# A change to a kernel

A Trainium2 kernel in Tile. Each change is traced through the code before it is run; then its result is given, and at the end why.

## The inputs

From the reference program:

~~~python
D_MODEL = 1024
BATCH = 1
SEQ = 1024
DEPTH = 1
MIX_A = D_MODEL // 2
MIX_B = D_MODEL - MIX_A
CHUNK = 128
A_GROUPS = 4
A_GROUP_DIM = MIX_A // A_GROUPS
B_HEAD_DIM = 64
B_HEADS = MIX_B // B_HEAD_DIM
LORA_W = 64
LORA_A = 64
LORA_G = 160
RWKV_COLS = 3 * MIX_B + LORA_W + LORA_A + LORA_G
IN_COLS = 2 * MIX_A + RWKV_COLS
FFN_HIDDEN = ((8 * D_MODEL + 3 * 256 - 1) // (3 * 256)) * 256
ALPHA = (2 * DEPTH) ** 0.25
BETA = (8 * DEPTH) ** -0.25
LN_EPS = 1e-5
GN_EPS = 64e-5
kernel_name = "hybrid_gmlp_rwkv7_deepnorm_adaln"
_drawn_inputs = setup_inputs
def setup_inputs(seed: int = 0) -> dict:
    key = jax.random.key(seed)
    ks = jax.random.split(key, 32)
    L, D = DEPTH, D_MODEL
    f32 = jnp.float32
    nrm = lambda k, shape, s: jax.random.normal(k, shape, f32) * s
    return {
        "x": nrm(ks[0], (BATCH, SEQ, D), 1.0),
        "c": nrm(ks[1], (BATCH, D), 1.0),
        "emb_ln_g": 1.0 + nrm(ks[2], (D,), 0.05),
        "emb_ln_b": nrm(ks[3], (D,), 0.02),
        "w_ada": nrm(ks[4], (L, D, 6 * D), 0.5 * D ** -0.5),
        "b_ada": nrm(ks[5], (L, 6 * D), 0.02),
        "w_in": nrm(ks[6], (L, D, IN_COLS), D ** -0.5),
        "mu_shift": jax.random.uniform(ks[7], (L, RWKV_COLS), f32),
        "sg_ln_g": 1.0 + nrm(ks[8], (L, MIX_A), 0.05),
        "sg_ln_b": nrm(ks[9], (L, MIX_A), 0.02),
        "w_s": nrm(ks[10], (L, A_GROUPS, CHUNK, CHUNK), CHUNK ** -0.5),
        "b_s": 1.0 + nrm(ks[11], (L, A_GROUPS, CHUNK), 0.1),
        "w0": jax.random.uniform(ks[12], (L, MIX_B), f32, -6.0, 1.0),
        "w_up": nrm(ks[13], (L, LORA_W, MIX_B), LORA_W ** -0.5),
        "a0": nrm(ks[14], (L, MIX_B), 0.1),
        "a_up": nrm(ks[15], (L, LORA_A, MIX_B), LORA_A ** -0.5),
        "g_up": nrm(ks[16], (L, LORA_G, MIX_B), LORA_G ** -0.5),
        "k_k": 0.85 + nrm(ks[17], (L, MIX_B), 0.05),
        "k_a": 1.0 + nrm(ks[18], (L, MIX_B), 0.05),
        "r_k": nrm(ks[19], (L, B_HEADS, B_HEAD_DIM), 0.1),
        "lnx_g": 1.0 + nrm(ks[20], (L, MIX_B), 0.05),
        "lnx_b": nrm(ks[21], (L, MIX_B), 0.02),
        "w_out": nrm(ks[22], (L, D, D), BETA * D ** -0.5),
        "ln1_g": 1.0 + nrm(ks[23], (L, D), 0.05),
        "ln1_b": nrm(ks[24], (L, D), 0.02),
        "w_ffn_in": nrm(ks[25], (L, D, 2 * FFN_HIDDEN), D ** -0.5),
        "w_ffn_out": nrm(ks[26], (L, FFN_HIDDEN, D), BETA * FFN_HIDDEN ** -0.5),
        "ln2_g": 1.0 + nrm(ks[27], (L, D), 0.05),
        "ln2_b": nrm(ks[28], (L, D), 0.02),
    }
def setup_inputs(seed=0):
    import zlib
    import numpy as np
    out = dict(_drawn_inputs(seed))
    spreads = {}
    factors = {'emb_ln_b': 2.949,
     'b_ada': 4.681,
     'sg_ln_g': 29.054,
     'sg_ln_b': 64.0,
     'b_s': 6.948,
     'w_up': 8.0,
     'a0': 8.0,
     'a_up': 2.76,
     'k_k': 61.137,
     'k_a': 8.0,
     'r_k': 3.532,
     'lnx_g': 28.231,
     'lnx_b': 64.0,
     'ln1_b': 2.848,
     'ln2_b': 2.741}
    for name, (base, spread) in spreads.items():
        noise = np.random.default_rng([zlib.crc32(name.encode()), seed]).standard_normal(out[name].shape)
        drawn = base * np.exp(spread * noise) if base else spread * noise
        out[name] = __import__('jax').numpy.asarray(drawn.astype(out[name].dtype))
    for name, factor in factors.items():
        out[name] = (out[name] * factor).astype(out[name].dtype)
    return out
~~~

## The kernel

This version passes the check below. Parts that the changes do not touch are left out, as marked.

~~~python
import math
from contextlib import ExitStack
import concourse.bass as bass
import concourse.tile as tile
from concourse import mybir
from concourse.masks import make_identity
from concourse._compat import with_exitstack
F32 = mybir.dt.float32
F32R = mybir.dt.float32r
F16 = mybir.dt.float16
AF = mybir.ActivationFunctionType
ALU = mybir.AluOpType
PSUM = bass.MemoryType.PSUM
DRAM = bass.MemoryType.DRAM
P = 128
S = 1024
D = 1024
NK = D // P
MIX = 512
FFN = 2816
NF = FFN // P
NH = NF // 2
# ... lines 23 to 28 left out
LAG = 24
# ... lines 30 to 35 left out
NZ = 7
MIXN = 3
FILLM = 6
WABUF = 4
XBUF = 14
NA = 1
NBB = 2
HRI = 1
WLV = (0,)
NM = 3
# ... lines 46 to 51 stand in the diff
GDEL = 7
TP2 = 7
TP3 = 8
E0 = 1
E1 = 2
E2 = 1
E3 = 1
EB = 0
H2V = (0, 1, 2, 3)
A1G = (0, 2)
# ... lines 62 to 70 left out
W4, W5 = 8, 4
# ... lines 72 to 74 left out
def kernel_body(ctx, tc, inp, out, dbg=None):
    nc = tc.nc
    dbg = dbg or {}
    V, A, G, T = nc.vector, nc.scalar, nc.gpsimd, nc.tensor
# ... lines 79 to 82 left out
    def f(ap):
        return ap.bitcast(F32)
    const = ctx.enter_context(tc.tile_pool(name="const", bufs=1))
    dram = ctx.enter_context(tc.tile_pool(name="dram", bufs=1, space=DRAM))
    wp = ctx.enter_context(tc.tile_pool(name="wp", bufs=5))
    psA = ctx.enter_context(tc.tile_pool(name="psA", bufs=3, space=PSUM))
    psR = ctx.enter_context(tc.tile_pool(name="psR", bufs=5, space=PSUM))
# ... lines 90 to 94 left out
    ca = actx.enter_context(tc.tile_pool(name="ca", bufs=1))
# ... lines 96 to 101 left out
    def cst(shape, name, pool=None, dt=F32):
        return (pool or const).tile(shape, dt, tag=name, name=name)
# ... lines 104 to 111 left out
    with tc.using_default_side("right"):
        hp = hctx.enter_context(tc.tile_pool(name="hp", bufs=1))
    hh = hp.tile([P, NK, S], F32R, tag="hh", name="hh")
    hl = hp.tile([P, NK, S], F32R, tag="hl", name="hl")
    ra = actx.enter_context(tc.tile_pool(name="ra", bufs=1))
    lora = ra.tile([P, S], F32, tag="lora", name="lora")
    wup = ra.tile([P, MIX], F32, tag="wup", name="wup")
    rkv = actx.enter_context(tc.tile_pool(name="rkv", bufs=NZ))
    sctx = ExitStack()
    st = sctx.enter_context(tc.tile_pool(name="st", bufs=1))
    xs = []
    for t in range(8):
# ... lines 124 to 126 left out
        xs.append(x)
# ... lines 128 to 137 left out
    vecs += [("g1", inp["ln1_g"][0]), ("b1", inp["ln1_b"][0]), ("mu", inp["mu_shift"][0][0:1792]),
# ... lines 139 to 142 left out
    for i, (n, ap) in enumerate(vecs):
        if len(ap.shape) == 2:
            r, w = ap.shape
            src = ap
        elif ap.shape[0] % P == 0:
            r, w = ap.shape[0] // P, P
            src = ap.rearrange("(r w) -> r w", w=w)
        else:
            r, w = 1, ap.shape[0]
            src = ap.rearrange("(r w) -> r w", w=w)
# ... lines 153 to 156 left out
        loads.append((stg[nrow:nrow + r, o:o + w], src))
# ... lines 158 to 165 left out
    s1c, b1c, s2c, b2c = (cst([P, NK], n) for n in ("s1c", "b1c", "s2c", "b2c"))
# ... lines 167 to 169 left out
    def ln_stats(pool, src, n, eps, rstd, nmean, tag):
        st = pool.tile([P, n // 512, 6], F32, tag=tag + "st", name=tag + "st")
        for i in range(n // 512):
            V.bn_stats(out=st[:, i, :], in_=src[:, i * 512:(i + 1) * 512])
        mv = pool.tile([P, 2], F32, tag=tag + "mv", name=tag + "mv")
        V.bn_aggr(out=mv, in_=st)
        ve = pool.tile([P, 1], F32, tag=tag + "ve", name=tag + "ve")
        V.tensor_scalar(out=ve, in0=mv[:, 1:2], scalar1=eps, scalar2=None, op0=ALU.add)
        i = G.tensor_tensor(out=rstd, in0=ve, in1=nhalf[:, 0:1], op=ALU.pow)
        return i, V.scalar_tensor_tensor(out=nmean, in0=mv[:, 0:1], scalar=-1.0, in1=rstd, op0=ALU.mult, op1=ALU.mult)
    def wload(src, n):
        wr = wp.tile([P, NK, n], F32, tag="w", name="wr")
        nc.sync.dma_start(wr, src.rearrange("(k p) n -> p k n", p=P))
        return wr
    def wsplit(wr, eng=V, alloc=None):
        shape = [int(s) for s in wr.shape]
        alloc = alloc or (lambda name: wp.tile(shape, F32R, tag="w", name=name))
        wh = alloc("wh")
        A.activation(wh, wr, AF.Copy)
        wl = alloc("wl")
        eng.tensor_tensor(out=wl, in0=wr, in1=f(wh), op=ALU.subtract)
        return wh, wl
    def mm_ws(w, xh, xl, m, alloc, name="mm", res=None):
        wh, wl = w
        res = [] if res is None else res
        for hf in range(2):
            cs = slice(hf * 512, hf * 512 + 512)
            ps = alloc(name)
            res.append(ps)
            for k in range(NK):
                T.matmul(ps[0:m, :], wh[:, k, 0:m], xh[:, k, cs], start=(k == 0), stop=False)
                T.matmul(ps[0:m, :], wh[:, k, 0:m], xl[:, k, cs], start=False, stop=False)
                T.matmul(ps[0:m, :], wl[:, k, 0:m], xh[:, k, cs], start=False, stop=(k == NK - 1))
# ... lines 203 to 212 left out
    def ada(b, pool):
        acc = pool.tile([P, 1024], F32, tag="acc", name="acc", bufs=2)
        for k in range(NK):
# ... lines 216 to 232 left out
        o = slice(4 * b, 4 * b + 4)
        V.scalar_tensor_tensor(out=s1c[:, o], in0=m[:, 1, :], scalar=1.0, in1=cl("eg", 4 * b, 4), op0=ALU.add, op1=ALU.mult)
        V.scalar_tensor_tensor(out=b1c[:, o], in0=m[:, 1, :], scalar=1.0, in1=cl("eb", 4 * b, 4), op0=ALU.add, op1=ALU.mult)
        V.tensor_tensor(out=b1c[:, o], in0=b1c[:, o], in1=m[:, 0, :], op=ALU.add)
    with sctx:
# ... lines 238 to 241 left out
        A.activation(csl, ct, AF.Tanh, scale=0.5)
        V.tensor_scalar(out=csl, in0=csl, scalar1=0.5, scalar2=0.5, op0=ALU.mult, op1=ALU.add)
        V.tensor_tensor(out=csl, in0=csl, in1=ct, op=ALU.mult)
        def hrs(hf):
# ... lines 246 to 249 left out
            for k in range(NK):
# ... lines 251 to 253 left out
                if k % 4:
                    A.activation(hr[hf][k // 2][:, k % 2, :], pt, AF.Copy)
# ... lines 256 to 259 left out
        inx = lambda name: st.tile([P, NK, P], F32R, tag="x", name=name, bufs=XBUF)
        mods = [ada(b, st) for b in range(2)]
        for k in range(NK):
            if k == 4:
                wfirst.append((wload(w_in[:, 2560:2688], P), P))
            next(mods[0])
            for dst, src in loads[0:NSML]:
                nc.sync.dma_start(dst, src)
# ... lines 268 to 278 left out
        wfirst.append((wload(w_in[:, 2688:2816], P), P))
        wr = wp.tile([P, NK, 96], F32, tag="w", name="wr")
        for i in range(3):
            nc.sync.dma_start(wr[:, :, 32 * i:32 * i + 32], w_in[:, 2816:2848].rearrange("(k p) n -> p k n", p=P))
        wfirst.append((wr, 96))
        wfirst = [(wsplit(w, V if i in WLV else G, None if i else inx), m) for i, (w, m) in enumerate(wfirst)]
        pfirst = [[None, None] for _ in range(3)]
        def some(i, hf, k0, k1):
# ... lines 287 to 289 left out
            cs, ps = slice(hf * 512, hf * 512 + 512), pfirst[i][hf][0:m, :]
            for k in range(k0, k1):
                T.matmul(ps, wh[:, k, 0:m], hh[:, k, cs], start=(k == 0), stop=False)
                T.matmul(ps, wh[:, k, 0:m], hl[:, k, cs], start=False, stop=False)
                T.matmul(ps, wl[:, k, 0:m], hh[:, k, cs], start=False, stop=(k == NK - 1))
        def makeh(b, hf, g=None, n0=0):
            for k in range(4 * b, 4 * b + 4):
                cs, hk = slice(hf * 512, hf * 512 + 512), hr[hf][k // 2][:, k % 2, :]
                A.activation(hh[:, k, cs], hk, AF.Identity, bias=b1c[:, k:k + 1], scale=s1c[:, k:k + 1])
                late = [G.tensor_scalar(out=hk, in0=hk, scalar1=s1c[:, k:k + 1], scalar2=b1c[:, k:k + 1],
                                        op0=ALU.mult, op1=ALU.add),
                        (G if k % 4 == HLG else V).tensor_tensor(out=hl[:, k, cs], in0=hk, in1=f(hh)[:, k, cs], op=ALU.subtract)]
                if g and k % 4 >= n0:
                    tc.keep_in_program_order(late[1])
                    next(g, None)
            return late
        drain(mods[0])
        makeh(0, 0, mods[1], NA)
        for i in range(4):
            if i == HRI:
                hrs(1)
                for _ in range(NM):
# ... lines 312 to 319 left out
        for hf in range(2):
            late = makeh(1, hf)
            for i in range(3):
                some(i, hf, 4, NK)
        G.tensor_scalar(out=omu, in0=cl("mu", 0, 15), scalar1=-1.0, scalar2=1.0, op0=ALU.mult, op1=ALU.add)
# ... lines 325 to 328 left out
        for i in late:
            masks.enter_context(tc.issue_after(i.ins if hasattr(i, 'ins') else i))
        with masks:
# ... lines 332 to 349 left out
            for h0 in (0, 64):
                hs = slice(h0, h0 + 64)
# ... lines 352 to 374 left out
            for e in range(2):
                G.tensor_copy(msk2[:, e, :], msk)
                pp = slice(64 * e, 64 * e + 64)
# ... lines 378 to 387 left out
        def sx(shape, name, dt=F32):
            return st.tile(shape, dt, tag="x", name=name, bufs=XBUF)
# ... lines 390 to 395 left out
        def shift(pp, z0, z1, m, mi):
            mu, om = cl("mu", mi), omu[:, mi:mi + 1]
            bd = rkv.tile([P, 1], F32, tag="bd", name="bd", bufs=2)
            A.activation(bd[0:m], pp[0][0:m, 511:512], AF.Copy, scale=mu[0:m])
            for ps, z in ((pp[0], z0), (pp[1], z1)):
                A.activation(z[0:m, :], ps[0:m, :], AF.Copy, scale=om[0:m])
# ... lines 402 to 411 left out
        for z, w in ((gda, S), (gua, MIX)):
            hi, lo = sx([P, w], "ghi", F32R), sx([P, w], "glo", F32R)
            A.activation(hi, z, AF.Copy)
            V.tensor_tensor(out=lo, in0=z, in1=f(hi), op=ALU.subtract)
            parts.append((hi, lo))
        for z, w, rs in ((gdb, S, slice(32, 64)), (gub, MIX, slice(64, 96))):
            r3 = sx([96, w], "gr3", F32R)
            A.activation(r3, z, AF.Copy)
            V.tensor_tensor(out=r3[rs], in0=z[rs], in1=f(r3)[rs], op=ALU.subtract)
            parts.append(r3)
        (gdh, gdl), (guh, gul), gd3, gu3 = parts
        for q in range(4):
            for hf in range(2):
                ts, qs = slice(hf * 512, hf * 512 + 512), slice(q * P, (q + 1) * P)
# ... lines 426 to 431 left out
                A.activation(go, pg, AF.Copy)
# ... lines 433 to 435 left out
        G.affine_select(out=wsr, in_=wsr, pattern=[[0, 4], [-1, P]], compare_op=ALU.is_ge, fill=0.0,
                        base=0, channel_multiplier=1)
# ... lines 438 to 452 left out
        V.tensor_scalar(out=cgd, in0=cgd, scalar1=0.5, scalar2=None, op0=ALU.mult)
# ... lines 454 to 457 left out
    rw = mctx.enter_context(tc.tile_pool(name="rw", bufs=1))
# ... lines 459 to 461 left out
    def rt(n, tag, name=None, shape=None, bufs=None, dt=F32):
        return rw.tile(shape or [P, n], dt, tag=tag, name=name or tag, bufs=bufs)
    def proj(q, res):
        for i, nm in enumerate("rkv"):
# ... lines 466 to 470 left out
            res.append((z0, z1))
# ... lines 472 to 474 left out
    def rwkv(q, hf, zr, zk, zv, carry):
        def rs(shape, tag, name=None, dt=F32, bufs=2):
            return rw.tile(shape, dt, tag=tag, name=name or tag, bufs=bufs)
        ts = slice(hf * 512, hf * 512 + 512)
        r, k, v = zr[hf], zk[hf], zv[hf]
        qs = slice(q * P, (q + 1) * P)
# ... lines 481 to 483 left out
        A.activation(sq, k, AF.Square, scale=cl("k_k", q))
        ps = pst("pw")
        T.matmul(ps, wup[0:64, qs], lora[0:64, ts], start=True, stop=True)
        u = rt(512, "t1", "u")
        A.activation(u, ps, AF.Tanh, bias=hw0[:, q:q + 1], scale=0.5)
        G.tensor_scalar(out=u, in0=u, scalar1=1.0, scalar2=None, op0=ALU.add)
        cg = rt(512, "t2", "cg")
        for i in (0, 256):
            V.tensor_tensor_scan(cg[:, i:i + 256], smask, u[:, i:i + 256], 0.0, ALU.mult, ALU.add)
        Pp = rt(0, "Pp", shape=[P, 8, C + 1])
# ... lines 494 to 496 left out
        A.activation(Pi, cg, AF.Exp, scale=0.5 * KAPPA)
        pC = rt(8, "pC", bufs=2)
        V.tensor_copy(pC, Pp[:, :, C])
        for _ in range(E0):
# ... lines 501 to 505 left out
        V.tensor_scalar(out=n8, in0=ps[:, 0:8], scalar1=1e-24, scalar2=None, op0=ALU.max)
        G.tensor_tensor(out=n8, in0=n8, in1=nhalf[:, 0:8], op=ALU.pow)
        nb = rt(0, "t3", "nb", shape=[P, 4, P])
        A.activation(nb.rearrange("p t (h j) -> p (t h) j", h=2), n8.unsqueeze(2).to_broadcast([P, 8, C]), AF.Copy)
# ... lines 510 to 512 left out
        A.activation(a2, ps, AF.Tanh, bias=ha0[:, q:q + 1], scale=0.5)
        for _ in range(E1):
# ... lines 515 to 519 left out
        G.tensor_scalar(out=a3, in0=a2, scalar1=0.5, scalar2=0.5, op0=ALU.mult, op1=ALU.add)
        kn = rt(512, "t2", "kn")
        V.scalar_tensor_tensor(out=kn, in0=k, scalar=cl("k_k", q), in1=ps, op0=ALU.mult, op1=ALU.mult)
        yield
        AR = rs([P, 2, 8, C], "AR")
        V.scalar_tensor_tensor(out=AR[:, 0, :, :], in0=c8(kn), scalar=-1.0, in1=Pp[:, :, 0:C],
                               op0=ALU.mult, op1=ALU.mult)
        V.tensor_tensor(out=AR[:, 1, :, :], in0=c8(r), in1=Pp[:, :, 1:C + 1], op=ALU.mult)
        BK = rt(0, "BK", shape=[P, 4, 4, C])
        Bv, Kv = BK[:, :, 0:4:3, :], BK[:, :, 1:3, :]
        V.tensor_tensor(out=kn, in0=kn, in1=Pi, op=ALU.mult)
        V.tensor_tensor(out=Bv, in0=c42(kn), in1=c42(a3), op=ALU.mult)
        yield
        G.tensor_scalar(out=a2, in0=a2, scalar1=hka[:, q:q + 1], scalar2=oka[:, q:q + 1], op0=ALU.mult, op1=ALU.add)
        kf = rt(512, "t1", "kf")
        G.tensor_tensor(out=kf, in0=k, in1=a2, op=ALU.mult)
        V.tensor_tensor(out=Kv, in0=c42(kf), in1=c42(Pi), op=ALU.mult)
        rk = rt(512, "t2", "rk")
        V.scalar_tensor_tensor(out=rk, in0=r, scalar=cl("r_k", q), in1=kf, op0=ALU.mult, op1=ALU.mult)
# ... lines 539 to 547 left out
        AW = rt(0, "AW", shape=[P, 4, 2, P])
        SB = rs([P, 4, 2, 2, 3 * C], "SB")
        UV = rs([P, 4, 2, 2, C], "UV")
        half = [(slice(0, 64), slice(64, 128)), (slice(64, 128), slice(0, 64))]
# ... lines 552 to 571 left out
        for tp in range(2):
# ... lines 573 to 577 left out
            A.activation(SB[:, 2 * tp:2 * tp + 2, :, :, P:P + C].rearrange("p t e h j -> p (t e) h j"),
                         ps.rearrange("p (t h j) -> p t h j", t=4, h=2), AF.Copy)
# ... lines 580 to 587 left out
        for e in range(2):
            kp = half[e][1]
            A.activation(UV[kp, :, e, :, :], ps[kp, :].rearrange("p (t h j) -> p t h j", t=4, h=2), AF.Copy)
        yield
        def each(fn):
            for t in range(4):
                for h in range(2):
                    for p in range(2):
                        fn(slice(p * 64, p * 64 + 64), t, h)
# ... lines 597 to 609 left out
        for e, (pp, _) in enumerate(half):
            A.activation(T1[pp, :, :, e * C:e * C + C], SB[pp, :, e, :, 0:C], AF.Copy)
        for e, (pp, _) in enumerate(half):
            V.tensor_tensor(out=T2[pp, :, :, e * C:e * C + C], in0=SB[pp, :, e, :, 0:C],
                            in1=T1[pp, :, :, e * C:e * C + C], op=ALU.subtract)
# ... lines 615 to 623 left out
        V.tensor_tensor(out=v8(Y), in0=ps.rearrange("p (x j) -> p x j", j=C), in1=bc(lm[1], 8, C), op=ALU.mult)
        G.tensor_tensor(out=v8(Y), in0=v8(Y), in1=bc(i16, 8, C), op=ALU.add)
        Z = v16("Z")
        for e, (pp, _) in enumerate(half):
            G.tensor_tensor(out=Z[pp], in0=T1[pp, :, :, e * C:e * C + C],
                            in1=lmT[pp].unsqueeze(1).unsqueeze(1).to_broadcast([C, 4, 2, C]), op=ALU.mult)
        G.tensor_tensor(out=v8(Z), in0=v8(Z), in1=bc(i16, 8, C), op=ALU.add)
# ... lines 631 to 647 left out
        G.tensor_tensor(out=v8(Ym), in0=v8(Y), in1=bc(i16, 8, C), op=ALU.subtract)
# ... lines 649 to 656 left out
        V.scalar_tensor_tensor(out=v8(E), in0=v8(Ym), scalar=-TS, in1=ps.rearrange("p (x j) -> p x j", j=C),
                               op0=ALU.mult, op1=ALU.add)
# ... lines 659 to 662 left out
        A.activation(W, ps4(ps), AF.Copy, scale=1.0 / TS)
# ... lines 664 to 672 left out
        V.scalar_tensor_tensor(out=v8(Z), in0=ps2.rearrange("p (x j) -> p x j", j=C), scalar=1.0 / TS, in1=v8(Z16),
                               op0=ALU.mult, op1=ALU.add)
# ... lines 675 to 681 left out
        A.activation(AW[:, :, :, C:P], o, AF.Copy)
        yield
        AU = rt(0, "AU", shape=[P, 4, 2, C])
        for tp in range(2):
            ps = pst("au")
            p4 = ps.rearrange("p (t h w) -> p t h w", t=2, h=2)
            ts2 = slice(2 * tp, 2 * tp + 2)
            for t in range(2):
                for h in range(2):
                    for pp, _ in half:
                        T.matmul(p4[pp, t, h, :], Z[pp, 2 * tp + t, h, :], AW[pp, 2 * tp + t, h, :], start=True, stop=True)
            A.activation(AU[:, ts2, :, :], p4[:, :, :, 0:C], AF.Copy)
            for e, (pp, _) in enumerate(half):
# ... lines 695 to 702 left out
        for e, (pp, _) in enumerate(half):
# ... lines 704 to 718 left out
        for _ in hstep(ps, lambda t, e, h: SB[:, t, e, h, P:P + C], lambda t, e, h: UV[:, t, e, h, :]):
            pass
        V.tensor_tensor(out=Hc.rearrange("p t e j -> p (t e) j"), in0=c64(ps),
                        in1=pC.unsqueeze(2).to_broadcast([P, 8, C]), op=ALU.mult)
# ... lines 723 to 726 left out
        ST = rt(0, "ST", shape=[P, 9, C])
# ... lines 728 to 732 left out
        for c in range(8):
# ... lines 734 to 738 left out
            for h in range(2):
                hs = slice(h * 64, h * 64 + 64)
# ... lines 741 to 746 left out
        ysb = rt(512, "t1", "ysb")
        A.activation(ysb, yp, AF.Copy)
        yq = pst("ys")
# ... lines 750 to 752 left out
        for c in range(first, 8):
            for h in range(2):
                hs = slice(h * 64, h * 64 + 64)
                T.matmul(oy[hs, c, :], ST[hs, c, :], RH[hs, c, :], start=True, stop=True)
        V.tensor_tensor(out=ysb, in0=ysb, in1=yq, op=ALU.add)
        sq = rt(512, "t3", "ysq")
        A.activation(sq, ysb, AF.Square)
        for _ in range(E2):
# ... lines 761 to 766 left out
        V.tensor_scalar(out=g8, in0=ps[:, 0:8], scalar1=GN_EPS, scalar2=None, op0=ALU.add)
        G.tensor_tensor(out=g8, in0=g8, in1=nhalf[:, 0:8], op=ALU.pow)
        nb = rt(0, "t3", "nb", shape=[P, 4, P])
        A.activation(nb.rearrange("p t (h j) -> p (t h) j", h=2), g8.unsqueeze(2).to_broadcast([P, 8, C]), AF.Copy)
        for _ in range(E3):
# ... lines 772 to 775 left out
        V.scalar_tensor_tensor(out=ysb, in0=ysb, scalar=cl("lxg", q), in1=ps, op0=ALU.mult, op1=ALU.mult)
        V.scalar_tensor_tensor(out=ysb, in0=ysb, scalar=cl("lxb", q), in1=bn, op0=ALU.add, op1=ALU.add)
        V.tensor_tensor(out=ysb, in0=ysb, in1=gg, op=ALU.mult)
# ... lines 779 to 781 left out
        A.activation(s, ps, AF.Square, scale=GELU_B)
        V.scalar_tensor_tensor(out=s, in0=s, scalar=1.0, in1=ps, op0=ALU.add, op1=ALU.mult)
        A.activation(s, s, AF.Tanh, scale=GELU_A)
        V.scalar_tensor_tensor(out=dst, in0=s, scalar=1.0, in1=ps, op0=ALU.add, op1=ALU.mult)
    def projg(c0):
        res = []
        pp = yield from mm_ws(wsplit(wload(w_in[:, c0:c0 + P], P)), hh, hl, P, pmm)
        for ps in pp:
            z = gm.tile([P, 512], F32, tag="gz", name="gz", bufs=2)
            gelu2(ps, z)
            res.append(z)
        return res
    def late(c0, tail, side=iter(())):
        run = None
        for g in range(4):
            gen, i, zz = projg(c0 + g * P), 0, None
            while True:
                try:
                    w = next(gen)
                except StopIteration as e:
                    zz = e.value
                    break
                yield w
                i += 1
                if g == 3 and i >= SD0 and i % 2 == 0:
                    w = next(side, None)
                    if w:
                        yield w
                if run and i >= GDEL and next(run, None) is not None:
                    yield 1
            if run:
                yield from run
            run = tail(g, zz)
        yield from run
    def gmlp_v():
        def tail(g, zz):
            for tp in range(2):
# ... lines 819 to 822 left out
                A.activation(vs, ps.rearrange("p (t d) -> p t d", t=4), AF.Copy)
# ... lines 824 to 827 left out
        yield from late(512, tail)
        for t in range(8):
            V.bn_aggr(out=vmv[:, t, :], in_=vst[:, t, :, :])
        V.tensor_scalar(out=vrs, in0=vmv[:, :, 1], scalar1=4.0 * LN_EPS, scalar2=None, op0=ALU.add)
        G.tensor_tensor(out=vrs, in0=vrs, in1=nhalf[:, 0:8], op=ALU.pow)
        V.scalar_tensor_tensor(out=vnm, in0=vmv[:, :, 0], scalar=-1.0, in1=vrs, op0=ALU.mult, op1=ALU.mult)
    def gmlp_u():
        def tail(g, zz):
            ws = gm.tile([P, 2, P], F32, tag="ws", name="ws")
            nc.sync.dma_start(ws, w_dram[:, g, :, :])
            for tp in range(2):
# ... lines 839 to 844 left out
                ps = pst("sg")
# ... lines 846 to 854 left out
        yield from late(0, tail, out_a())
    def modrest():
        for j in range(16, 48, 2):
            acc = gm.tile([P, 256], F32, tag="acc", name="acc")
            for k in range(0, NK, 4):
# ... lines 860 to 872 left out
        V.scalar_tensor_tensor(out=s2c, in0=modc[:, 32:40], scalar=1.0, in1=cl("g1", 0, 8), op0=ALU.add, op1=ALU.mult)
        V.scalar_tensor_tensor(out=b2c, in0=modc[:, 32:40], scalar=1.0, in1=cl("b1", 0, 8), op0=ALU.add, op1=ALU.mult)
        V.tensor_tensor(out=b2c, in0=b2c, in1=modc[:, 24:32], op=ALU.add)
# ... lines 876 to 885 left out
    def out_w(k):
        if not gt1:
            gt1.append(wp.tile([P, D], F32, tag="w", name="gt1"))
# ... lines 889 to 891 left out
        V.tensor_tensor(out=wr, in0=wr, in1=gt1[0], op=ALU.mult)
        w2 = wr.rearrange("p (n w) -> p n w", n=2)
        A.activation(outk(hh, k), w2, AF.Copy)
        V.tensor_tensor(out=outk(hl, k), in0=w2, in1=f(outk(hh, k)), op=ALU.subtract)
    def out_a():
# ... lines 897 to 899 left out
        m0.append(mixout(0))
        next(m0[0])
    def out_b():
        for i, k in enumerate(KO[4:]):
            out_w(k)
            yield OY
            for _ in range(MB[i]):
                yield next(m0[0])
    def mixout(t, wide=None):
        tsl = slice(t * P, (t + 1) * P)
        src = y_dram[:, tsl].rearrange("(k p) t -> p k t", p=P)
        if wide:
            yh, yl, raw = wide
            ya, yr = raw[:, 0:4, :], raw[:, 4:8, :]
        elif t > 3:
            yh, yl = (bl[0].tile([P, NK, P], F32R, tag=n, name=n) for n in ("yh", "yl"))
            ya, yr = (bl[0].tile([P, 4, P], F32, tag="yr", name="yr") for _ in range(2))
        else:
            ya, yr = (rkv.tile([P, 4, P], F32, tag="z", name="yr") for _ in range(2))
            yh, yl = ([rkv.tile([P, 4, P], F32R, tag="z", name=n) for _ in range(2)] for n in ("yh", "yl"))
        def rows(y, k0, k1):
            return y[:, k0:k1, :] if t > 3 else y[k0 // 4][:, k0 % 4:(k1 - 1) % 4 + 1, :]
        def part(k0, k1, yr):
            nc.sync.dma_start(yr, src[:, k0:k1, :])
            A.activation(rows(yh, k0, k1), yr, AF.Copy)
            V.tensor_tensor(out=rows(yl, k0, k1), in0=yr, in1=f(rows(yh, k0, k1)), op=ALU.subtract)
        if t:
            part(0, 4, ya)
        else:
            part(0, 3, ya[:, 0:3, :])
        part(4, NK - 1, yr[:, 0:3, :])
# ... lines 931 to 933 left out
        for n, i in [(n, i) for kr in ((0, 4), (4, 6), (6, 7), (7, 8)) for n in range(2) for i in range(*kr)]:
            k = KO[i]
            if k == 3 and n == 0 and t == 0:
                part(3, 4, ya[:, 3:4, :])
            if k == NK - 1 and n == 0:
                part(NK - 1, NK, yr[:, 3:4, :])
# ... lines 940 to 944 left out
            T.matmul(ps, rows(yl, k, k + 1)[:, 0, :], outk(hh, k)[:, n, :], start=False, stop=(k == NK - 1))
# ... lines 946 to 953 left out
    def skip(t, x, ag, ab, second):
        nc.sync.dma_start(x, inp["x"][0, t * P:(t + 1) * P, :])
        tc.keep_in_program_order(A.activation(x, x, AF.Identity, bias=nma[:, t:t + 1], scale=rsa[:, t:t + 1]))
        for n, e in ((0, G), (1, second)):
            ns = slice(n * 512, n * 512 + 512)
            tc.keep_in_program_order(e.tensor_tensor(out=x[:, ns], in0=x[:, ns], in1=ag[:, ns], op=ALU.mult))
            e.tensor_tensor(out=x[:, ns], in0=x[:, ns], in1=ab[:, ns], op=ALU.add)
    def norm1(pool, t, x, sk, mo):
        for n in range(2):
            ns = slice(n * 512, n * 512 + 512)
# ... lines 964 to 966 left out
        A.activation(x, x, AF.Identity, bias=rr[:, 1:2], scale=rr[:, 0:1])
        nc.sync.dma_start(x1_dram[t * P:(t + 1) * P, :], x)
    def mixfirst():
# ... lines 970 to 976 left out
        nxt = m0[0]
        for t in range(4):
# ... lines 979 to 981 left out
            cur = nxt
            for _ in range(MP if t else 2):
# ... lines 984 to 987 left out
            if t < 3:
                nxt = mixout(t + 1)
                next(nxt)
            pss = yield from cur
            norm1(rw, t, r, sk[t], pss)
            early.append(r)
# ... lines 994 to 996 left out
        with tc.using_default_side("right"):
            bl.append(wctx.enter_context(tc.tile_pool(name="bl", bufs=1)))
        m4.append(mixout(4))
        for _ in range(2 * NK - 2):
            yield next(m4[0])
    def mix(a, b, n):
        i = 0
        for w in a:
            yield w
            i += 1
            if i % n == 0:
                w = next(b, None)
                if w is not None:
# ... lines 1010 to 1014 left out
    z = [[] for _ in range(4)]
    carry = [rt(C, "carry", f"carry{q}", bufs=2) for q in range(4)]
    batch = lambda b: rwkv(b // 2, b % 2, *z[b // 2], carry[b // 2])
    class Fill:
# ... lines 1019 to 1028 left out
        def rest(self):
            while self.gens:
                drain(self.gens.pop(0))
            self.got = 0
# ... lines 1033 to 1040 left out
    gm = gmx.enter_context(tc.tile_pool(name="gm", bufs=1))
# ... lines 1042 to 1046 left out
    live, nxt, age, rnd = [], 0, LAG, 0
    started = 0
    while live or nxt < 8:
        if nxt < 8 and len(live) < 2 and (not live or age >= (LAGL if nxt == 7 else LAG)):
            if nxt % 2 == 0 and nxt:
                pj.rest()
            live.append(batch(nxt))
            nxt += 1
            age = 0
        if nxt % 2 == 1 and nxt < 7 and age == PJ0:
            pj = Fill(proj(nxt // 2 + 1, z[nxt // 2 + 1]))
        done = nxt == 8 and not pj.gens and not fill.gens
# ... lines 1059 to 1061 left out
        if nxt == 8 and len(live) == 1 and started < 2:
            pj.rest()
            fill.rest()
            if not started:
                fill = Fill(out_b())
                fill.rest()
            started = 2
            fill = Fill(mixfirst())
        live = [g for g in live if step(g)]
        age += 1
        rnd += 1
        busy = bool(pj.gens)
        pj.give(FILLP)
        fill.give(FILLM if started == 2 else FILL3 if nxt >= 7 else FILL if busy else FILL2)
    fill.rest()
    mctx.close()
    actx.close()
    dump("y", y_dram); dump("modc", modc)
    fctx = ExitStack()
# ... lines 1081 to 1086 stand in the diff
    pinned = []
    def pin(ins):
# ... lines 1089 to 1096 stand in the diff
        return t
    w_fi = inp["w_ffn_in"][0]
    w_fo = inp["w_ffn_out"][0]
    O1, O2, O3, O4, O22, OS1, OS2 = 0, 4, 0, 4, 8, 12, 16
    order = [kk + NH * i for kk in range(NH) for i in range(2)]
    QA11, QA12, QS1, QS2, QA22, QS3, QS4 = range(7)
    class Col:
# ... lines 1104 to 1110 stand in the diff
            return wload(w_fi[:, o + self.m * P:o + (self.m + 1) * P], P)
        def prod(self, ps, w, h, l, o, more=False):
            for k in range(4):
                ks = slice(k * P, (k + 1) * P)
                T.matmul(ps, w[:, 0, ks], h[:, o + k, :], start=k == 0 and not more, stop=False, skip_group_check=more)
                T.matmul(ps, w[:, 0, ks], l[:, o + k, :], start=False, stop=False, skip_group_check=more)
                T.matmul(ps, w[:, 1, ks], h[:, o + k, :], start=False, stop=k == 3, skip_group_check=more)
            return ps
        def first(self):
            self.started = True
            self.p1 = self.prod(pmm("p1"), self.w1 or comb(self.g0, "wc"), a1h, a1l, O1)
        def first_out(self):
# ... lines 1123 to 1128 stand in the diff
            pin(V.tensor_tensor(out=self.sg, in0=self.p2, in1=self.s1, op=ALU.add))
            pin(A.activation(self.sg, self.sg, AF.Silu))
        def sums(self):
            wu = self.wu or self.load(FFN)
            self.u0, self.u1 = wu[:, 0:4, :], wu[:, 4:8, :]
            self.t1 = tsum(self.u0, self.g0)
# ... lines 1135 to 1166 stand in the diff
                nxt.sums()
            self.prod(b, w3, a2h, a2l, O4, True)
            add(u4, e, u4)
            if nxt and not nxt.started:
                nxt.split1()
            self.prod(e, w4n, a2h, a2l, O22, True)
            add(s1, b, s1)
            pin(G.tensor_tensor(out=s1, in0=s1, in1=self.sg, op=ALU.mult))
            self.f0 = s1
            if nxt:
                nxt.split6()
            add(u2, e, u2)
            pin(A.activation(u2, u2, AF.Silu))
            pin(G.tensor_tensor(out=u4, in0=u4, in1=u2, op=ALU.mult))
            self.f1 = u4
# ... lines 1182 to 1189 stand in the diff
        next(m5)
        rowload(ag, "emb_ln_g")
# ... lines 1192 to 1200 stand in the diff
                for k in range(4):
                    T.transpose(pt[:, k * P:(k + 1) * P], x[:, (4 * kh + k) * P:(4 * kh + k + 1) * P], ident)
                for k in range(4):
                    kk = 4 * kh + k
                    if kh and t in H2V:
                        V.tensor_scalar(out=r[:, kk, :], in0=pt[:, k * P:(k + 1) * P], scalar1=s2c[:, kk:kk + 1],
                                        scalar2=b2c[:, kk:kk + 1], op0=ALU.mult, op1=ALU.add)
                    else:
                        A.activation(r[:, kk, :], pt[:, k * P:(k + 1) * P], AF.Identity, bias=b2c[:, kk:kk + 1],
                                     scale=s2c[:, kk:kk + 1])
            if t < 4:
                tsl = slice(t * P, (t + 1) * P)
                A.activation(a1h[:, :, tsl], r, AF.Copy)
                (G if t in A1G else V).tensor_tensor(out=a1l[:, :, tsl], in0=r, in1=f(a1h)[:, :, tsl], op=ALU.subtract)
# ... lines 1215 to 1222 stand in the diff
        nxt, feats = m4[0], 0
        for t in range(4):
            cur, nxt = nxt, (mixout(t + 5, ys[t // 2] if t % 2 == 0 else None) if t else m5) if t < 3 else None
            skip(t + 4, xs[t], ag, ab, V)
            for _ in range(2):
                if t:
                    steps(cur, 5)
                if feats < 2 * t and feats < t + 3:
                    feat(feats, early[feats] if feats < 4 else xs[feats - 4])
                    feats += 1
            pss = drain(cur)
            if t and nxt:
                next(nxt)
            norm1(bp, t + 4, xs[t], xs[t], pss)
        cs = [Col(m) for m in order[0:NCOL]]
        for c in cs[0:2]:
            c.first()
        for t in range(feats, 8):
            if t == TP2:
                cs[0].second()
            if t == TP3:
                cs[1].second(pst)
# ... lines 1245 to 1247 left out
    dump("x1", x1_dram)
    with tc.using_default_side("right"):
        aq = fi.enter_context(tc.tile_pool(name="aq", bufs=1))
    a2h, a2l = (aq.tile([P, 20, 512], F32R, tag=n, name=n) for n in ("a2h", "a2l"))
    ft = fi.enter_context(tc.tile_pool(name="ft", bufs=1))
    def tmp(name):
        return ft.tile([P, 512], F32, tag="tmp", name=name, bufs=8)
    def tsum(a, b):
        t = ft.tile([P, 4, P], F32, tag="ts", name="ts", bufs=4)
        pin(G.tensor_tensor(out=t, in0=a, in1=b, op=ALU.subtract))
# ... lines 1258 to 1285 stand in the diff
        pin(A.activation(t[:, 0, :], src, AF.Copy))
# ... lines 1287 to 1300 stand in the diff
        yield
        sub(lo.f0, lo.f0, lo.f1)
        yield
        put(QS3, kk, lo.f0)
    def upper(kk, lo, c):
        put(QA12, kk, c.f0)
        put(QA22, kk, c.f1)
        yield
        pin(V.tensor_tensor(out=lo.f1, in0=lo.f1, in1=c.f1, op=ALU.add))
        put(QS1, kk, lo.f1)
        sub(c.f1, c.f1, lo.f0)
        put(QS2, kk, c.f1)
# ... lines 1313 to 1333 stand in the diff
            lo = c
            tails.append(lower(m % NH, lo))
        else:
            tails.append(upper(m % NH, lo, c))
    while tails:
        hook()
    pinned.clear()
    fr, wr = (wp.tile([P, 2, 512], F32, tag="w", name=n) for n in ("fr", "wr"))
    nc.scalar.dma_start(fr, q_dram[QA11][0].rearrange("k p n -> p k n"))
    nc.scalar.dma_start(wr, w_fo[0:2 * P, 0:512].rearrange("(k p) n -> p k n", p=P))
    ahead = [(split2(wp, "w", fr[:, i, :], "fs"), split2(wp, "w", wr[:, i, :], "ws")) for i in range(2)]
    fi.close()
    with ExitStack() as octx:
        ob = octx.enter_context(tc.tile_pool(name="ob", bufs=1))
        B11 = ob.tile([P, NH, 512], F32, tag="b11", name="b11")
        ring = octx.enter_context(tc.tile_pool(name="ring", bufs=6))
        op = octx.enter_context(tc.tile_pool(name="op", bufs=1))
        B12, B21, B22 = (op.tile([P, NH, 512], F32, tag=n, name=n) for n in ("b12", "b21", "b22"))
        half = lambda n: slice(n * 512, n * 512 + 512)
# ... lines 1353 to 1361 left out
        def product(q, w, pss, more=False, pre=None, tail=0, done=None, every=2, ahead=(), dq=nc.sync):
            last = []
            def mm(t, kk, fs, ws):
                ts = slice(t * P, (t + 1) * P)
# ... lines 1366 to 1369 left out
            for kk in range(NH):
# ... lines 1371 to 1377 left out
                else:
# ... lines 1379 to 1381 left out
                    else:
# ... lines 1383 to 1387 left out
                        fs = split2(ring, "s", fr[:, kk - k0, :], "fs")
                    if kk == NH - tail:
                        wt = ob.tile([P, 5, 2, 512], F32R, tag="b11", name="wt")
                    ws = split2(ring, "s", w[:, kk, :], "ws", wt[:, kk - NH + tail] if kk >= NH - tail else None)
                if kk >= NH - tail:
                    last.append((kk, fs, ws))
# ... lines 1394 to 1401 left out
            for t in range(4):
                for x in last:
                    mm(t, *x)
                if not tail:
                    pending.append((1 + every * t, done(t, pss[t])))
# ... lines 1407 to 1413 left out
        def add(e, o, a, b, op=ALU.add):
            tc.keep_in_program_order(e.tensor_tensor(out=o, in0=a, in1=b, op=op))
        def norm2(t):
# ... lines 1417 to 1425 left out
            if t == 7:
                for n in range(2):
                    V.scalar_tensor_tensor(out=r2[:, half(n)], in0=r2[:, half(n)], scalar=mv[:, 0:1], in1=lg[:, half(n)],
                                           op0=ALU.subtract, op1=ALU.mult)
            else:
                G.tensor_tensor(out=nm, in0=nm, in1=rr, op=ALU.mult)
                for _ in range(NWAIT):
# ... lines 1433 to 1446 left out
        def rows(*l):
            for dst, src in l:
                nc.sync.dma_start(dst, src.unsqueeze(0).to_broadcast([P, D]))
        wfo(B11, 0, 0, 2, 4, nc.scalar)
        diff = lambda o, a, b, k: add(V, o[:, k, :], a[:, k, :], b[:, k, :], ALU.subtract)
        s1 = stile("s1")
# ... lines 1453 to 1457 left out
        def gated(t, n, src, out=None):
            out = temp() if out is None else out
            add(V, out, src, gt2[:, half(n)], ALU.mult)
            yield
            add(V, R[t][:, half(n)], R[t][:, half(n)], out)
        def copied(dst):
            def done(t, ps):
                A.activation(dst[:, t, :], ps, AF.Copy)
# ... lines 1466 to 1490 left out
        product(QA11, B11, psa, pre=pre1, ahead=ahead, dq=nc.scalar, done=copied(s1))
        def pre5(k):
            diff(B11, B12, B11, k)
            chunks(k, B21, 1, 0)
            if k == 3:
                A.activation(gab, gab, AF.Copy, scale=ALPHA)
            if k > 3 and k % 2 == 0:
                pending.append((0, skip2(k // 2 - 2)))
        product(QS1, B11, psb, pre=pre5, done=copied(s5))
        def pre2(k):
            if k in (0, 2, 4):
                wfo(B22, 1, 1, 2 * k, min(2 * k + 4, NH))
            if k < 8 and k % 2 == 0:
                pending.append((0, skip2(4 + k // 2)))
# ... lines 1505 to 1513 left out
        def done6(t, ps):
            u = u4[:, t, :]
            add(V, u, ps, s1[:, t, :])
            yield
            x = s5[:, t, :]
            add(V, x, u, x, ALU.subtract)
# ... lines 1520 to 1542 left out
        def done3(t, ps):
            u = s1[:, t, :]
# ... lines 1545 to 1564 left out
def kernel(**inputs):
# ... lines 1566 to 1572 left out
    for name in _INS:
        a = _np.ascontiguousarray(inputs[name])
        arrays[f"in_{name}_dram"] = a
        args[name] = nc.dram_tensor(f"in_{name}_dram", a.shape, _mybir.dt.from_np(a.dtype), kind="ExternalInput").ap()
    outs = []
    for i, (shape, dtype) in enumerate(_OUTS):
        dt = _mybir.dt.from_np(_np.dtype(dtype))
        outs.append(nc.dram_tensor(f"out_{i}_dram", shape, dt, kind="ExternalOutput").ap())
# ... lines 1581 to 1584 left out
~~~

## The check

Each version is built for the chip and then run in the instruction-level simulator with its race detector on. The run must end, and the outputs must be finite and agree with the reference within bounds. A version can fail by a data race, a semaphore race, a deadlock, NaN or inf, wrong values, a read of memory that it has not written, or a refusal by the build. The simulator fills memory that was never written with NaN and refuses most reads of bytes that still belong to an earlier tile. Tile gives a tile its slot at its first write; tiles of one tag take their slots in the order in which the code first writes them, while other ready work may be reordered; a deadlock over slots is found when the kernel is built. The race detector takes semaphore waits and drains, with what follows from them, as order. Queue order serves between TensorE's matmuls and transposes, except in the row-tile case below; on another engine it does not order a compute instruction's write after an earlier compute instruction's read, whatever the distance. It also counts as data races, when nothing orders them, two engines on one PSUM bank and 32-partition quadrant, reads included; two matmuls from different row tiles of one tiling mode into one bank and quadrant; and two Pool instructions in which different Q7 cores both read or both write the same 16 partitions, the cores being counted from each operand's start partition. A wait on an engine's compute instruction covers its earlier compute instructions. Most reads of SBUF or PSUM bytes last written under another tensor's name are refused, padding included.

## Change 1, to the kernel above

~~~diff
--- before.py
+++ after.py
@@ -46,6 +46,7 @@
 NSML = 3
 HLG = 9
 NCOL = 3
+NEARLY = 4
 NWAIT = 6
 RLATE = 10
 MODC = 0.5
@@ -1081,6 +1082,7 @@
     fi = ExitStack()
     ap = fi.enter_context(tc.tile_pool(name="ap", bufs=1))
     w4 = fi.enter_context(tc.tile_pool(name="w4", bufs=W4))
+    w5 = fi.enter_context(tc.tile_pool(name="w5", bufs=W5))
     a1h, a1l = (ap.tile([P, NK, 512], F32R, tag=n, name=n) for n in ("a1h", "a1l"))
     q_dram = [[dram.tile([min(2, NH - k), P, 1024 if j in PAIRS else 512], F32, name=f"q{j}_{k}")
                for k in range(0, NH, 2)] for j in range(7)]
@@ -1089,8 +1091,8 @@
         return tc.keep_in_program_order(ins) if pinned else ins
     def pair4(name):
         return w4.tile([P, 2, 512], F32R, tag="w4", name=name)
-    def comb(src, name):
-        t = pair4(name)
+    def comb(src, name, t=None):
+        t = pair4(name) if t is None else t
         v = [t[:, i, :].rearrange("p (k n) -> p k n", n=P) for i in range(2)]
         pin(A.activation(v[0], src, AF.Copy))
         pin(V.tensor_tensor(out=v[1], in0=src, in1=f(v[0]), op=ALU.subtract))
@@ -1104,7 +1106,7 @@
         def __init__(self, m):
             self.m = m
             self.sg = self.w1 = None
-            self.started, self.wu = False, None
+            self.started, self.wu, self.both = False, None, False
             wg = self.load(0)
             self.g0, self.g1 = wg[:, 0:4, :], wg[:, 4:8, :]
         def load(self, o):
@@ -1123,6 +1125,10 @@
             self.s1 = tmp("s1")
             pin(A.activation(self.s1, self.p1, AF.Copy))
         def second(self, alloc=pmm):
+            self.both = alloc is None
+            if self.both:
+                self.prod(self.p1, comb(self.g1, "wc"), a1h, a1l, O2, True)
+                return
             self.p2 = self.prod(alloc("p2"), comb(self.g1, "wc"), a1h, a1l, O2)
         def second_out(self):
             self.sg = tmp("sg")
@@ -1135,32 +1141,39 @@
             self.t2 = tsum(self.u1, self.t1)
         def split1(self):
             self.w1 = comb(self.g0, "wc")
-        def split6(self):
-            self.w6 = comb(self.t2, "wc")
-        def rest(self, start, nxt, hook):
+        def split6(self, pool=None):
+            self.pool = pool
+            self.w6 = comb(self.t2, "wc", self.other())
+        def other(self):
+            return self.pool.tile([P, 2, 512], F32R, tag="w5", name="wc") if self.pool else None
+        def rest(self, start, nxt, hook, late=False):
             add = lambda o, a, b: pin(V.tensor_tensor(out=o, in0=a, in1=b, op=ALU.add))
-            w2 = None if self.sg else comb(self.g1, "wc")
+            w2 = None if self.sg or self.both else comb(self.g1, "wc")
             b = self.prod(pst("pb"), self.w6, a2h, a2l, OS2)
             start()
             s1 = self.s1
-            w5 = comb(self.t1, "wc")
+            u2 = tmp("u2")
+            add(u2, b, s1)
+            w5 = comb(self.t1, "wc", self.other())
+            if late:
+                hook()
             t3 = tsum(self.u1, self.u0)
-            u2 = tmp("u2")
             if w2 is not None:
                 self.prod(self.p1, w2, a1h, a1l, O2, True)
-            add(u2, b, s1)
-            hook()
             w7 = comb(t3, "wc")
             t4 = tsum(self.g1, self.t2)
-            hook()
+            if late:
+                hook()
             self.prod(b, w5, a2h, a2l, OS1, True)
-            if w2 is not None:
+            if self.sg is None:
                 self.sg = tmp("sg")
                 pin(A.activation(self.sg, self.p1, AF.Silu))
             w3 = comb(self.u1, "wc")
             e = self.prod(pst("pe"), w7, a2h, a2l, O3)
             u4 = tmp("u4")
             add(u4, b, s1)
+            if not late:
+                hook()
             w4n = comb(t4, "wc")
             hook()
             if nxt:
@@ -1182,8 +1195,8 @@
     with ExitStack() as bctx:
         bp = bctx.enter_context(tc.tile_pool(name="bp", bufs=2))
         xs = [bp.tile([P, D], F32, tag="x", name="xb", bufs=4) for t in range(4)]
-        ys = [[w4.tile([P, NK, P], dt, tag=n, name="yw", bufs=b) for dt in (F32R, F32R, F32)]
-              for n, b in (("w4", W4), ("w5", W5))]
+        ys = [[p.tile([P, NK, P], dt, tag=n, name="yw") for dt in (F32R, F32R, F32)]
+              for p, n in ((w4, "w4"), (w5, "w5"))]
         ag, ab = (bp.tile([P, D], F32, tag=n, name=n, bufs=1) for n in ("ag", "ab"))
         next(m4[0])
         m5 = mixout(5, ys[0])
@@ -1192,9 +1205,12 @@
         rowload(ab, "emb_ln_b")
         V.tensor_scalar(out=ab, in0=ab, scalar1=ALPHA, scalar2=None, op0=ALU.mult)
         raw = []
+        def s1sum(j):
+            r = raw[j + 4]
+            pin(G.tensor_tensor(out=r[:, 0:4, :], in0=r[:, 0:4, :], in1=r[:, 4:8, :], op=ALU.add))
         def feat(t, x):
-            n, b = ("w4", W4) if t < 6 else ("w5", W5)
-            r = w4.tile([P, NK, P], F32, tag=n, name="h2r", bufs=b)
+            p, n = (w4, "w4") if t < 6 else (w5, "w5")
+            r = p.tile([P, NK, P], F32, tag=n, name="h2r")
             raw.append(r)
             for kh in range(2):
                 pt = pst("pt2")
@@ -1215,8 +1231,8 @@
                 return
             r0 = raw[t - 4]
             V.tensor_tensor(out=r0[:, 0:4, :], in0=r0[:, 0:4, :], in1=r[:, 0:4, :], op=ALU.subtract)
-            V.tensor_tensor(out=r0[:, 4:8, :], in0=r0[:, 4:8, :], in1=r0[:, 0:4, :], op=ALU.add)
-            V.tensor_tensor(out=r0[:, 4:8, :], in0=r0[:, 4:8, :], in1=r[:, 4:8, :], op=ALU.subtract)
+            if t < 7:
+                s1sum(t - 4)
         def steps(g, n):
             for _ in range(n):
                 next(g)
@@ -1258,28 +1274,31 @@
         return t
     for c in cs[0:2]:
         c.first_out()
+    pinned.append(1)
+    cs[0].sums()
+    s1sum(3)
+    def part(j, o, src):
+        sl = slice(j * P, (j + 1) * P)
+        pin(A.activation(a2h[:, o:o + 4, sl], src, AF.Copy))
+        pin(V.tensor_tensor(out=a2l[:, o:o + 4, sl], in0=src, in1=f(a2h)[:, o:o + 4, sl], op=ALU.subtract))
+    for j in range(4):
+        r0, r1 = raw[j], raw[j + 4]
+        s2 = tmp("s2").rearrange("p (k n) -> p k n", n=P)
+        pin(V.tensor_tensor(out=s2, in0=r1[:, 4:8, :], in1=r0[:, 0:4, :], op=ALU.subtract))
+        part(j, 16, s2)
+        pin(V.tensor_tensor(out=r0[:, 4:8, :], in0=r0[:, 4:8, :], in1=s2, op=ALU.subtract))
     cs[0].second_out()
     if TP3 > 7:
         cs[1].second(pst)
     cs[1].second_out()
+    cs.append(Col(order[3]))
     for c in cs[2:]:
         c.first()
         c.first_out()
-        c.second()
-        c.second_out()
-    for j in range(4):
-        sl = slice(j * P, (j + 1) * P)
-        r0, r1 = raw[j], raw[j + 4]
-        def part(o, src):
-            n = int(src.shape[1])
-            pin(A.activation(a2h[:, o:o + n, sl], src, AF.Copy))
-            pin(V.tensor_tensor(out=a2l[:, o:o + n, sl], in0=src, in1=f(a2h)[:, o:o + n, sl], op=ALU.subtract))
-        pin(G.tensor_tensor(out=r1[:, 0:4, :], in0=r1[:, 0:4, :], in1=r1[:, 4:8, :], op=ALU.add))
-        part(8, r1[:, 4:8, :])
-        part(12, r1[:, 0:4, :])
-        pin(G.tensor_tensor(out=r1[:, 4:8, :], in0=r1[:, 4:8, :], in1=r0[:, 0:4, :], op=ALU.subtract))
-        part(0, r0)
-        part(16, r1[:, 4:8, :])
+        c.second(None)
+        if c is cs[2]:
+            for j in range(4):
+                part(j, 12, raw[j + 4][:, 0:4, :])
     def split2(pool, tag, src, name, t=None):
         if t is None:
             t = pool.tile([P, 2, 512], F32R, tag=tag, name=name)
@@ -1287,14 +1306,20 @@
         pin(V.tensor_tensor(out=t[:, 1, :], in0=src, in1=f(t[:, 0, :]), op=ALU.subtract))
         return t
     sub = lambda o, a, b: pin(V.tensor_tensor(out=o, in0=a, in1=b, op=ALU.subtract))
-    cs += [None] * (len(order) - NCOL)
-    tails = []
+    cs += [None] * (len(order) - NEARLY)
+    def late():
+        for o, src in ((0, lambda j: raw[j][:, 0:4, :]), (4, lambda j: raw[j][:, 4:8, :]),
+                       (8, lambda j: raw[j + 4][:, 4:8, :])):
+            for j in range(4):
+                part(j, o, src(j))
+            yield
+    tails = [late()]
     def hook():
         if tails and next(tails[0], True):
             tails.pop(0)
     def put(j, kk, t):
         if j in PAIRS:
-            t = f(split2(w4, "w5", t, "qp", w4.tile([P, 2, 512], F32R, tag="w5", name="qp", bufs=W5))).rearrange("p i n -> p (i n)")
+            t = f(split2(w5, "w5", t, "qp")).rearrange("p i n -> p (i n)")
         nc.sync.dma_start(q_dram[j][kk // 2][kk % 2], t)
     def lower(kk, lo):
         put(QA11, kk, lo.f0)
@@ -1313,21 +1338,20 @@
         yield
         sub(c.f0, c.f0, c.f1)
         put(QS4, kk, c.f0)
-    pinned.append(1)
-    cs[0].sums()
-    cs[0].split6()
+    cs[0].split6(w5)
     for i, m in enumerate(order):
         c = cs[i]
         if i + 1 < len(order) and cs[i + 1] is None:
             cs[i + 1] = Col(order[i + 1])
             cs[i + 1].wu = cs[i + 1].load(FFN)
         def start(c=c, i=i):
-            if i >= NCOL:
+            if i >= NEARLY:
                 c.first_out()
-            hook()
-        if i >= NCOL:
+            for _ in range((0, 1, 2, 1)[min(i, 3)]):
+                hook()
+        if i >= NEARLY:
             c.first()
-        c.rest(start, cs[i + 1] if i + 1 < len(order) else None, hook)
+        c.rest(start, cs[i + 1] if i + 1 < len(order) else None, hook, i == 0)
         while tails:
             hook()
         if i % 2 == 0:
~~~

### Trace

1. The diff in order, no judgement.
   - `NEARLY = 4`.
   - Pool `w5`, `bufs=W5` (4), separate from `w4`, which held tag "w5" with `bufs=W5`.
   - `comb` and `split6` accept a destination; `other()` returns a "w5" tile when `self.pool` is set.
   - `second(None)` accumulates into `self.p1`.
   - `rest` writes `u2` earlier and moves the hooks under `late`.
   - `ys`, `feat` and `put` use the new pool.
   - `s1sum` runs in `feat` for t = 4..6, and `s1sum(3)` later; the S4 formula is rewritten.
   - The a2 parts are split into o=16 first, o=12 inside the `cs[2]` trip, and o=0, 4, 8 in the generator `late()`.
   - A fourth early column is made; the pinning starts earlier; `start` calls 0, 1, 2, 1 hooks.

2. Values of the a2 operand. Write a11, a12 for `raw[j]` and a21, a22 for `raw[j+4]`.
   - Old: `r0[0:4]` = a11−a21 = S3; `r0[4:8]` = a12+S3−a22; offset 8 a22; 12 a21+a22; 16 a22−S3.
   - New: `s2` = `r1[4:8]` − `r0[0:4]` = a22−S3, and `r0[4:8]` = a12−s2 = a12−a22+S3. These are the same.
   - `s1sum` overwrites `r[0:4]` with a21+a22. Does the S3 subtraction still see a21? It is written before `s1sum(t - 4)` for t<7, and `s1sum(3)` comes after every `feat`, so Tile's WAR tracking orders them. `r1[4:8]` is no longer overwritten, so offset 8 still gets a22 late.
   - `raw[j + 4]` exists, since `raw.append(r)` opens `feat`. Values agree.

3. Are the a2 slices written before their products? In `cs[0].rest`:
   - `OS2` = 16: all four `part(j, 16, s2)` are emitted in the earlier loop.
   - First late hook: o=0. Second late hook: o=4.
   - `prod(b, w5, ..., OS1)` reads 12, written while `c is cs[2]`.
   - `w7` product reads `O3` = 0, written.
   - The hook after `w4n` writes o=8; then `O4` = 4 and `O22` = 8 are read.
   Each `yield` gives None, so `late()` stays at the head until exhausted. `while tails: hook()` retires it before `lower` is appended. Nothing is read unwritten.

4. Slots of tag "w4" (8). After the `feat` trips at t=1..3 (two each), `raw[0..5]` hold six slots, so two remain. They used to be freed before `cs[0].rest`; now they last until `late()`. Can this jam?
   - The combs of `cs[0..3]` first and second each go to a product emitted right after, so two slots suffice.
   - `cs[0]`'s `w6` and `w5` go to the other pool.
   - `w7` takes one free slot. After the second hook `raw[0..3]` have had their last reads, so `w3` and `w4n` have room.
   The later `part` calls allocate nothing in this tag. No cycle.

5. Slots of tag "w5" (4). First writes: three `ys[1]` tiles, `raw[6]`, `raw[7]`, `w6`, `w5`, then the "qp" tiles. `ys[1]` is finished by `mixout(7, ...)` before `feat(6)`. Then `raw[6]`, `raw[7]`, `w6`, `w5` fill exactly four. A "qp" appears only from `lower` and `upper`, after `late()`, when these have had their reads. Total bytes are as before: the same eight and four 4 KiB tiles.

6. Slots of tag "tmp" (8).
   - Early: s1_0, s1_1, four `s2`, sg_0, sg_1 make eight. s1_2, s1_3, u2_0, u4_0 reuse the four `s2` slots, whose readers all precede.
   - i=1: s1_0, u4_0, s1_1, sg_1, s1_2, s1_3, u2_1, u4_1 = 8; u2_0 and sg_0 are done.
   - i=2: would s1_0, u4_0, s1_1, u4_1, s1_2, s1_3, u2, sg, u4 be nine? `start` gives two hooks first; the second `upper` step emits the last uses of `lo.f1` and `lo.f0`. That leaves seven.
   - i=3: s1_2, u4_2, s1_3, u2, sg, u4 = 6.
   - i=4: s1_2, u4_2, s1_3, u4_3, s1_4, u2, sg, u4 = 8, all freed slots earlier in program order.
   - Later even trips repeat eight. It is tight but sufficient.

7. Tag "w" (5): wg_0..2, wu_0, wg_3 make five. `nxt.sums()` loads wu_1 after `t4` (last use of wg_0) and after `w3` (last use of wu_0). At i=3, `Col(order[4])` and its `wu` join wg_3 and wu_3: four. Tag "ts" (4): t1..t4 of one column, and the next column's `t1` follows `w5` and its `t2` follows `t4`. Both hold.

8. PSUM. `second(None)` calls `prod(self.p1, ..., True)`: `start` is False for k=0. The Trainium skill's PSUM page says a matmul without `first_mm` adds where the bit is set; `first` set those bits, and `first_out` on ScalarE does not alter them. The p1 tile keeps its bank, so no other group clears it. In `rest`, `w2` is None when `both`, and `if self.sg is None` takes Silu of p1, equal to the old p2+s1. p1_2 and p1_3 hold two psA banks until i=2 and i=3; p1_4 comes at i=4. The ScalarE copy between the two groups is tracked on p1, so engines do not meet on that bank.

9. Early `add(u2, b, s1)`: `b` then holds only the `w6` product, as in the old order, because `prod(b, w5, ...)` still follows. `s1` is taken after `start()`, where `first_out` sets it for i≥4.

10. Pinned order. `pinned.append(1)` now precedes the s2 work. Every pinned instruction depends on earlier-written ones or on unpinned DMA and TensorE work, whose inputs are also earlier. The `lower` lines left out allocate no visible new tag in the diff.

11. Names. Redefining `late` at body level replaces the gmlp helper, but `gmlp_v` and `gmlp_u` were drained by `fill.rest()` before. `part` in `mixout` is local. `w5` inside `rest` is local, and `put` closes over the pool. `self.pool` is set by `split6`, called before each `rest`. G's `s1sum` operands are SBUF, legal for Pool.

12. Weighing: no fault follows. The riskiest new access is `u2`, `sg` and `u4` of `cs[2]` in the eight "tmp" slots; the two hooks in `start` close it. The deferred o=0, 4, 8 slices are closed by the three hooks ahead of their products. The forecast is that the version passes, with residual risk in the omitted lines and tight slots.

Verdict before the run: it passes the check (chance of passing: 86 in 100).

### Result

The version passed the check.

## Why change 1 passed

A near version deadlocked:

~~~text
DeadlockException: Deadlock detected!
Tile u4_9215 (needed by I-9216, InstTensorTensor from kernel.py::1150) is waiting for a slot of tag 'tmp' of pool 'ft' (bufs=8); all of that tag's slots are held by s1_8799, s1_8801, s1_8870, s1_8911, sg_9197, u2_9173, u4_9000, u4_9106.
Tile wr_9380 (needed by I-9381, InstDMACopy from kernel.py::183) is waiting for a slot of tag 'w' of pool 'wp' (bufs=5); all of that tag's slots are held by wr_8852, wr_9229, wr_9268, wr_9270, wr_9378.
If the tiles on a line above must be live at the same time, raise bufs= for their tag or give some of them another tag.
  line 1605, in kernel: with _tile.TileContext(nc) as tc:
~~~

From that version to this one:

~~~diff
--- before.py
+++ after.py
@@ -1348,5 +1348,5 @@
             if i >= NEARLY:
                 c.first_out()
-            if i:
+            for _ in range((0, 1, 2, 1)[min(i, 3)]):
                 hook()
         if i >= NEARLY:
~~~

The place most easily broken is `u4 = tmp("u4")` in the trip i=2, because `tmp` has `bufs=8`. With column k's tile written s1_k, the tiles of that tag still to be read there are s1_0, u4_0, s1_1, u4_1, s1_2, s1_3, u2_2 and sg_2: eight, so u4_2 is a ninth. s1_3 is among them because the fourth column now runs `c.first_out()` early. s1_0 and u4_0 wait for the second stage of `upper`: `lo.f1` is summed and stored, then `sub(c.f1, c.f1, lo.f0)`.

In `rest`, every hook outside `late` now follows `u4`, so only `start` can run that stage in time. `for _ in range((0, 1, 2, 1)[min(i, 3)]):` gives two hooks at i=2, which retire two tiles and leave six plus u4_2.

The near version gave one hook there, through `if i:`. Its message shows u4_9215 waiting while four s1, two u4, one u2 and one sg hold all eight slots. The wait for wr_9380 in tag "w" is likely a consequence: those weight tiles belong to later trips.

The deciding rule is program order: `pinned` is set here, so `pin` hands both the `add` into u4_2 and the sums of `upper`, all on VectorE, to `tc.keep_in_program_order`, and a release written after the ninth request cannot come first. Before the change, three hooks preceded `u4` (one in `start`, two in `rest`).

On a chip. No chip run of this version is shown, and a pass in the simulator leaves that open.

The trace in hindsight. The forecast was right. Step 6 decided it: it counted nine tiles at i=2, found the two hooks in `start` and the stage of `upper` they reach, and got seven live. Its other counts hold: eight early, eight at i=1, six at i=3, eight at i=4.

Step 10 is false in "The `lower` lines left out": `lower` is printed whole, from `put(QA11, kk, lo.f0)` through two yields to `put(QS3, kk, lo.f0)`.

Step 8's placing of p1 in psA rests on the definition of `pmm`, which is left out. The pass settles for the build the slot doubts of steps 4 to 7, and for the simulator the deferred a2 slices of step 3.

To carry over. When a change moves generator steps past a tile request, or makes one more column's tiles live early, count for each first trip the tiles of that tag still to be read, and check that the step holding their last reads is written before the request.
